# A change to a kernel

A Trainium2 kernel in Tile. Each change is traced through the code before it is run; then its result is given, and at the end why.

## The inputs

From the reference program:

~~~python
D_MODEL = 1024
BATCH = 1
SEQ = 512
DEPTH = 1
CHUNK = 64
EPS = 1e-6
ATT_HEADS = 16
ATT_KV_HEADS = 2
HEAD_DIM = 64
ATT_GROUP = ATT_HEADS // ATT_KV_HEADS
ATT_WIDTH = ATT_HEADS * HEAD_DIM
KV_WIDTH = ATT_KV_HEADS * HEAD_DIM
WINDOW = 128
WINDOW_CHUNKS = WINDOW // CHUNK
KEY_BLOCK = (WINDOW_CHUNKS + 1) * CHUNK
ROPE_DIM = HEAD_DIM // 4
ROPE_THETA = 500000.0
SG_BLOCK = 128
SG_GROUPS = 8
SG_WIDTH = 1024
SG_GROUP_WIDTH = SG_WIDTH // SG_GROUPS
N_BRANCHES = 2
IN_SIZES = [ATT_WIDTH, KV_WIDTH, KV_WIDTH, ATT_WIDTH,
            SG_WIDTH, SG_WIDTH, SG_WIDTH,
            N_BRANCHES * D_MODEL]
IN_WIDTH = int(sum(IN_SIZES))
IN_SPLITS = [int(s) for s in np.cumsum(IN_SIZES)[:-1]]
N_META = 16
D_MIX = D_MODEL
D_POOL = D_MIX // 4
POOL_WINDOWS = (2, 4, 8, 16)
POOL_GROUPS = len(POOL_WINDOWS)
POOL_GW = D_POOL // POOL_GROUPS
D_CONV = D_MIX // 4
CONV_K = 31
D_RNN = D_MIX - D_POOL - D_CONV
RG_HEADS = 8
RG_HD = D_RNN // RG_HEADS
RG_CONV_K = 4
RG_C = 8.0
def setup_inputs(seed=0):
    out = dict(first_inputs(seed))
    for name, value in second_inputs(seed + 1).items():
        if name != "x":
            out[name + "_2"] = value
    return out
def setup_inputs(seed=0):
    import zlib
    import numpy as np
    out = dict(_drawn_inputs(seed))
    spreads = {}
    factors = {'b_merge': 23.925,
     'att_sinks': 48.332,
     'sg_ln_g': 8.0,
     'sg_ln_b': 40.453,
     'convb_dw_b_2': 5.869,
     'convb_ln_g_2': 3.67,
     'convb_ln_b_2': 8.0,
     'rg_b_a_2': 62.499,
     'rg_b_x_2': 42.084,
     'sg_b': 3.02}
    for name, (base, spread) in spreads.items():
        noise = np.random.default_rng([zlib.crc32(name.encode()), seed]).standard_normal(out[name].shape)
        drawn = base * np.exp(spread * noise) if base else spread * noise
        out[name] = __import__('jax').numpy.asarray(drawn.astype(out[name].dtype))
    for name, factor in factors.items():
        out[name] = (out[name] * factor).astype(out[name].dtype)
    return out
~~~

## The kernel

This version passes the check below. Parts that the changes do not touch are left out, as marked.

~~~python
from collections import deque
from contextlib import ExitStack
import numpy as np
import concourse.bass as bass
import concourse.tile as tile
from concourse import mybir
from concourse.masks import make_identity
from concourse._compat import with_exitstack
F32 = mybir.dt.float32
F32R = mybir.dt.float32r
AF = mybir.ActivationFunctionType
ALU = mybir.AluOpType
AX = mybir.AxisListType
PSUM = bass.MemoryType.PSUM
EPS = 1e-6
S = 512
D = 1024
NM = 16
T2 = S + NM
NEG = -1e30
C_BM, C_PS, C_DW, C_DB, C_LG, C_LB, C_RW, C_RB, C_BA, C_BX, C_LAM, C_N = (
    0, 16, 18, 80, 82, 84, 86, 102, 106, 110, 114, 118)
class Weights:
    def __init__(self, nc, pool, chunks):
        self.nc, self.pool, self.chunks = nc, pool, chunks
        self.raw_free = deque(["r0", "r1"])
        self.sets = deque([(pool, "w0"), (pool, "w1")])
        self.raw = {}
        self.ready = {}
        self.retired = set()
        self.n_dma = self.n_split = self.n_get = 0
    def load(self, most=9):
        while self.n_dma < len(self.chunks) and self.raw_free and self.n_dma < most + self.n_get:
            ap, a, b = self.chunks[self.n_dma]
            tag = self.raw_free.popleft()
            t = self.pool.tile([128, a, b], F32, tag=tag, name="raw")
            self.nc.sync.dma_start(out=t, in_=ap)
            self.raw[self.n_dma] = (t, tag)
            self.n_dma += 1
    def split(self):
        nc = self.nc
        _, a, b = self.chunks[self.n_split]
        raw, rtag = self.raw.pop(self.n_split)
        pool, tag = self.sets.popleft()
        t = pool.tile([128, 2, a, b], F32R, tag=tag, name="wsp")
        h = a // 2
        for s in (slice(0, h), slice(h, a)):
            nc.scalar.activation(out=t[:, 0, s, :], in_=raw[:, s, :], func=AF.Copy)
            nc.vector.tensor_tensor(out=t[:, 1, s, :], in0=raw[:, s, :],
                                    in1=t[:, 0, s, :].bitcast(F32), op=ALU.subtract)
        self.raw_free.append(rtag)
        self.ready[self.n_split] = (t, (pool, tag))
        self.n_split += 1
    def pump(self):
        self.load()
        if self.n_split < self.n_dma and self.sets and self.n_split < self.n_get + 3:
            self.split()
            self.load()
    def get(self):
        while self.n_split <= self.n_get:
            self.load()
            self.split()
        i = self.n_get
        self.n_get += 1
        t, key = self.ready.pop(i)
        return t, key
    def release(self, key):
        if key[1] not in self.retired:
            self.sets.append(key)
    def lend(self, tag):
        self.retired.discard(tag)
        self.sets.append((self.pool, tag))
    def retire(self, tag):
        self.retired.add(tag)
        self.sets = deque(k for k in self.sets if k[1] != tag)
@with_exitstack
def two_blocks_kernel(ctx: ExitStack, tc: tile.TileContext, d, out):
    nc = tc.nc
    ctx.enter_context(tc.manual_schedule())
    cp = ctx.enter_context(tc.tile_pool(name="cp", bufs=1))
    sp = ctx.enter_context(tc.tile_pool(name="sp", bufs=1))
    gbp = ctx.enter_context(tc.tile_pool(name="gbp", bufs=2))
    pp = ctx.enter_context(tc.tile_pool(name="pp", bufs=2))
    tfp = ctx.enter_context(tc.tile_pool(name="tfp", bufs=2))
    trp = ctx.enter_context(tc.tile_pool(name="trp", bufs=1))
    sm = ctx.enter_context(tc.tile_pool(name="sm", bufs=4))
    pm = ctx.enter_context(tc.tile_pool(name="pm", bufs=4, space=PSUM))
    pt = ctx.enter_context(tc.tile_pool(name="pt", bufs=2, space=PSUM))
    def slot(i, shape, dt, name):
        return sp.tile(shape, dt, tag=f"S{i}", name=name)
    def bank(shape=(128, 512)):
        return pm.tile(list(shape), F32, tag="mm", name="mm")
    def bank2(shape):
        return pt.tile(list(shape), F32, tag="t2", name="t2")
    act = nc.scalar.activation
    tt = nc.vector.tensor_tensor
    ts = nc.vector.tensor_scalar
    stt = nc.vector.scalar_tensor_tensor
    mm = nc.tensor.matmul
    def f32(ap):
        return ap.bitcast(F32)
    w_in, w_in2 = d["w_in"], d["w_in_2"]
    def ca(w, c, r=0):
        return (w[r:r + 1024, c:c + 256].rearrange("(k p) n -> p k n", p=128), 8, 256)
    def cb(w, c, r=0):
        return [(w[r + 512 * h:r + 512 * h + 512, c:c + 512].rearrange("(k p) n -> p k n", p=128), 4, 512)
                for h in range(2)]
# ... lines 108 to 119 left out
    def c_up(q):
        return [ca(d["w_up_2"], 1024 * q + 256 * i) for i in range(4)]
    def c_dn(q):
        return cb(d["w_down_2"], 0, 1024 * q) + cb(d["w_down_2"], 512, 1024 * q)
    chunks += c_up(0) + c_up(1) + c_dn(0) + c_up(2) + c_dn(1) + c_up(3) + c_dn(2) + c_dn(3)
    W = Weights(nc, sp, chunks)
    pending = []
    now = [0]
    auto = [True]
    def later(fn, n=1, prio=1):
        pending.append((now[0] + n, prio, len(pending), fn))
    def tick():
        now[0] += 1
        due = sorted((e for e in pending if e[0] <= now[0]), key=lambda e: (e[0], e[1], e[2]))
        for e in due:
            pending.remove(e)
        for e in due:
            e[3]()
        if auto[0]:
            W.pump()
    load = nc.sync.dma_start
    xt = slot(2, [128, 4, 1024], F32, "xt")
    for t in range(2):
        load(out=xt[:, t, :], in_=d["x"][t * 128:(t + 1) * 128, :])
    g1 = gbp.tile([128, 1024], F32, tag="gb", name="g1")
    load(out=g1, in_=d["norm_g"].partition_broadcast(128))
    W.load(1)
    for t in range(2, 4):
        load(out=xt[:, t, :], in_=d["x"][t * 128:(t + 1) * 128, :])
    ident = cp.tile([128, 128], F32, name="ident")
    make_identity(nc, ident)
    cols = cp.tile([128, C_N], F32, name="cols")
    cs = gbp.tile([128, 2, 512], F32, tag="gb", name="cs")
    permf = tfp.tile([128, 512], F32, tag="tf", name="permf")
    maskf = pp.tile([128, 1024], F32, tag="p", name="maskf")
    ind = cp.tile([128, 128], F32, name="ind")
    sink = cp.tile([128, 16], F32, name="sink")
    load(out=permf[:, 0:128], in_=d["perm"])
    load(out=cs, in_=d["rope"].rearrange("a p n -> p a n"))
    load(out=maskf[64:66, :], in_=d["maskk"])
    load(out=ind[64:66, :], in_=d["ind"])
# ... lines 161 to 163 left out
    nsink = cp.tile([128, 16], F32, name="nsink")
    nh = cp.tile([128, 1], F32, name="nh")
    nc.gpsimd.memset(nh, -0.5)
    perm = cp.tile([128, 128], F32R, name="perm")
    def rstd_of(ss, n, scale=1.0 / D):
        ms = sm.tile([128, 1], F32, tag="ms", name="ms")
        ts(out=ms[:n], in0=ss, scalar1=scale, scalar2=EPS, op0=ALU.mult, op1=ALU.add)
        rs = sm.tile([128, 1], F32, tag="rs", name="rs")
        nc.gpsimd.tensor_tensor(out=rs[:n], in0=ms[:n], in1=nh[:n], op=ALU.pow)
        return rs
    def rms(x, n, g, dst, junk):
        ss = sm.tile([128, 1], F32, tag="ss", name="ss")
        act(out=junk, in_=x, func=AF.Square, accum_out=ss[:n])
        rs = rstd_of(ss[:n], n)
        stt(out=dst, in0=x, scalar=rs[:n], in1=g[:n], op0=ALU.mult, op1=ALU.mult)
    def tr8(nat, n, hi, lo, c0):
        t2 = bank2([128, 8, 128])
        for k in range(8):
            nc.tensor.transpose(t2[:, k, 0:n], nat[0:n, k * 128:(k + 1) * 128], ident[0:n, 0:n])
        act(out=hi[:, :, c0:c0 + n], in_=t2[:, :, 0:n], func=AF.Copy)
        tt(out=lo[:, :, c0:c0 + n], in0=t2[:, :, 0:n], in1=f32(hi[:, :, c0:c0 + n]), op=ALU.subtract)
    def split2(hi, lo, src, scale=None):
        if scale is None:
            act(out=hi, in_=src, func=AF.Copy)
            tt(out=lo, in0=src, in1=f32(hi), op=ALU.subtract)
        else:
            act(out=hi, in_=src, func=AF.Copy, scale=scale)
            stt(out=lo, in0=src, scalar=scale, in1=f32(hi), op0=ALU.mult, op1=ALU.subtract)
    def mmT(parts, w, m, xh, xl, nk=8, mid=True):
        c = slice(m * 128, m * 128 + 128)
        for k in range(nk):
            for ps, s in parts:
                mm(ps, w[:, 0, k, c], xh[:, k, s], start=(k == 0), stop=False)
                mm(ps, w[:, 0, k, c], xl[:, k, s], start=False, stop=False)
            if mid and k == nk * 3 // 4 - 1:
                tick()
        for k in range(nk):
            for ps, s in parts:
                mm(ps, w[:, 1, k, c], xh[:, k, s], start=False, stop=(k == nk - 1))
    def mmN(ps, w, k0, xh, xl, t, start, stop, nk=4, kk=None):
        c = slice(t * 128, t * 128 + 128)
        ks = list(range(nk)) if kk is None else kk
        for i, k in enumerate(ks):
            mm(ps, xh[:, k0 + k, c], w[:, 0, k, :], start=start and i == 0, stop=False)
            mm(ps, xl[:, k0 + k, c], w[:, 0, k, :], start=False, stop=False)
            mm(ps, xh[:, k0 + k, c], w[:, 1, k, :], start=False, stop=stop and i == len(ks) - 1)
    full = slice(0, 512)
    hT = slot(0, [128, 8, 512], F32R, "hTh"), slot(1, [128, 8, 512], F32R, "hTl")
    for t in range(4):
        rms(xt[:, t, :], 128, g1, xt[:, t, :], slot(3, [128, 1024], F32, "junk"))
    W.pump()
    for t in range(4):
        tr8(xt[:, t, :], 128, hT[0], hT[1], t * 128)
    nc.vector.tensor_copy(perm, permf[:, 0:128])
    ts(out=nsink, in0=sink, scalar1=-1.0, scalar2=None, op0=ALU.mult)
    kt = slot(4, [128, 4096], F32R, "kt")
    KH = kt[:, 0:2048].rearrange("p (g m k) -> p g m k", g=2, m=4)
    KS = kt[:, 2048:3072].rearrange("p (g k) -> p g k", g=2)
    pTl = kt[:, 3072:4096].rearrange("p (b n) -> p b n", b=2)
    vt = slot(7, [128, 4096], F32R, "vt")
    VP = vt[:, 0:3072].rearrange("p (l m g c) -> p l m g c", l=2, m=4, g=2)
    pTh = vt[:, 3072:4096].rearrange("p (b n) -> p b n", b=2)
    for g in range(2):
        nc.vector.tensor_copy(KH[64:66, g, :, :], maskf[64:66, :].rearrange("p (m k) -> p m k", m=4))
    zero = cp.tile([128, 64], F32, name="zero")
    nc.gpsimd.memset(zero, 0.0)
    for c in (0, 128):
        nc.gpsimd.tensor_copy(VP[:, :, :, :, c:c + 64].rearrange("p l m g c -> p (l m g) c"),
                              zero.unsqueeze(1).to_broadcast([128, 16, 64]))
    aT = slot(2, [128, 8, 512], F32, "aT")
    uT = slot(3, [128, 8, 512], F32, "uT")
    hs = {}
    hst = [slot(5 + i, [128, 4, 2, 512], F32R, "hs") for i in range(2)]
    for i in range(2):
        nc.vector.tensor_copy(hst[i][64:66, :, 0, :].rearrange("p s (m q) -> p s m q", m=4),
                              ind[64:66, :].unsqueeze(1).unsqueeze(1).to_broadcast([2, 4, 4, 128]))
    def rope(ps, done):
        qh = trp.tile([128, T2], F32R, tag="qh", name="qh")
        ql = trp.tile([128, T2], F32R, tag="ql", name="ql")
        t1 = tfp.tile([128, 512], F32, tag="tf", name="t1")
        split2(qh[:, full], ql[:, full], ps)
        tt(out=t1, in0=ps, in1=cs[:, 0, :], op=ALU.mult)
        def rot():
            p2 = bank()
            mm(p2, perm, qh[:, full], start=True, stop=False)
            mm(p2, perm, ql[:, full], start=False, stop=True)
            t2 = tfp.tile([128, 512], F32, tag="tf", name="t2")
            tt(out=t2, in0=p2, in1=cs[:, 1, :], op=ALU.mult)
            tt(out=t1, in0=t1, in1=t2, op=ALU.add)
            done(t1)
        later(rot, 2)
    def k_done(t1):
        for g in range(2):
            src = t1[g * 64:g * 64 + 64, :]
            own = KS[g * 64:g * 64 + 64, g, :]
            act(out=own, in_=src, func=AF.Copy)
            if g == 0:
                act(out=KS[64:128, 0, :], in_=src, func=AF.Copy)
        for g in range(2):
            src = t1[g * 64:g * 64 + 64, :]
            own = KS[g * 64:g * 64 + 64, g, :]
            tt(out=KS[0:64, g, :], in0=src, in1=f32(own), op=ALU.subtract)
            act(out=KH[0:64, g, 1:4, 0:128], in_=src[:, 0:384].rearrange("p (m k) -> p m k", m=3), func=AF.Copy)
            act(out=KH[0:64, g, 1:4, 128:256], in_=src[:, 128:512].rearrange("p (m k) -> p m k", m=3), func=AF.Copy)
            act(out=KH[0:64, g, 0, :], in_=src[:, 0:256], func=AF.Copy)
    def q_done(j):
        Q, jj = divmod(j, 2)
        def f(t1):
            h = hs[Q] = hst[Q % 2]
            for par in range(2):
                s = 2 * jj + par
                src = t1[par * 64:par * 64 + 64, :]
                act(out=h[0:64, s, :, :], in_=src.unsqueeze(1).to_broadcast([64, 2, 512]), func=AF.Copy)
                if par:
                    act(out=h[64:128, s, 1, :], in_=src, func=AF.Copy)
                own = h[par * 64:par * 64 + 64, s, 1, :]
                tt(out=h[64:128, s, 1, :], in0=src, in1=f32(own), op=ALU.subtract)
        return f
    def v_tile(ps):
        t1 = tfp.tile([128, 512], F32, tag="tf", name="vT")
        act(out=t1, in_=ps, func=AF.Copy)
        def f():
            p2 = bank([128, 4, 2, 64])
            for m in range(4):
                nc.tensor.transpose(p2[:, m, :, :].rearrange("p g c -> p (g c)"),
                                    t1[:, m * 128:m * 128 + 128], ident)
            split2(VP[:, 0, :, :, 64:128], VP[:, 1, :, :, 64:128], p2)
        later(f, 2)
    def score(Q, m):
        g, h = Q // 2, hs[Q]
        q = slice(m * 128, m * 128 + 128)
        k0 = max(m - 1, 0)
        sc = bank2([128, 4, 256])
        for s in range(4):
            mm(sc[:, s, :], h[0:66, s, 0, q], KH[0:66, g, m, :], start=True, stop=False)
            mm(sc[:, s, :], h[:, s, 1, q], KS[:, g, k0 * 128:k0 * 128 + 256], start=False, stop=True)
        mx = sm.tile([128, 4], F32, tag="mx", name="mx")
        nc.vector.tensor_reduce(out=mx, in_=sc, axis=AX.X, op=ALU.max)
        neg = sm.tile([128, 4], F32, tag="neg", name="neg")
        stt(out=neg, in0=mx, scalar=-0.125, in1=nsink[:, 4 * Q:4 * Q + 4], op0=ALU.mult, op1=ALU.min)
        dsk = sm.tile([128, 4], F32, tag="dsk", name="dsk")
        tt(out=dsk, in0=sink[:, 4 * Q:4 * Q + 4], in1=neg, op=ALU.add)
        p = pp.tile([128, 4, 256], F32, tag="p", name="p")
        den = sm.tile([128, 4], F32, tag="den", name="den")
        es = sm.tile([128, 4], F32, tag="es", name="es")
        nk = 256 if m else 128
        for s in range(4):
            act(out=p[:, s, 0:nk], in_=sc[:, s, 0:nk], func=AF.Exp, scale=0.125, bias=neg[:, s:s + 1],
                accum_out=den[:, s:s + 1])
        act(out=es, in_=dsk, func=AF.Exp)
        tt(out=den, in0=den, in1=es, op=ALU.add)
        rd = sm.tile([128, 4], F32, tag="rd", name="rd")
        nc.vector.reciprocal(out=rd, in_=den)
        for s in range(4):
            ts(out=p[:, s, 0:nk], in0=p[:, s, 0:nk], scalar1=rd[:, s:s + 1], scalar2=None, op0=ALU.mult)
        later(lambda: probT(Q, m, p), 3)
    def probT(Q, m, p):
        nb = 2 if m else 1
        t2 = bank2([128, 2, 512])
        for b in range(nb):
            for s in range(4):
                o = ((s % 2) * 2 + s // 2) * 128
                nc.tensor.transpose(t2[:, b, o:o + 128], p[:, s, b * 128:b * 128 + 128], ident)
        for b in range(nb):
            split2(pTh[:, b, :], pTl[:, b, :], t2[:, b, :])
        later(lambda: pv(Q, m), 2, 0)
    def pv(Q, m):
        g = Q // 2
        k0 = max(m - 1, 0)
        nb = 2 if m else 1
        ps = bank()[:, 0:256]
        n = 6 * nb
        i = 0
        for b in range(nb):
            for par in range(2):
                vs_ = slice(64 - 64 * par, 192 - 64 * par)
                r = slice(par * 256, par * 256 + 256)
                for vl, pr in ((0, pTh), (0, pTl), (1, pTh)):
                    mm(ps, VP[:, vl, k0 + b, g, vs_], pr[:, b, r], start=(i == 0), stop=(i == n - 1))
                    i += 1
        act(out=aT[:, 2 * Q:2 * Q + 2, m * 128:m * 128 + 128],
            in_=ps.rearrange("p (j q) -> p j q", j=2), func=AF.Copy)
    halves = (slice(0, 256), slice(256, 512))
    def projT(w, m, hv=False):
        ps = bank()
        if hv:
            for s in halves:
                mmT([(ps[:, s], s)], w, m, hT[0], hT[1], mid=(s is halves[1]))
        else:
            mmT([(ps, full)], w, m, hT[0], hT[1])
        return ps
    cur = {}
    def unit_q(j):
        if j % 2 == 0:
            cur["w"] = W.get()
        rope(projT(cur["w"][0], j % 2), q_done(j))
        if j % 2:
            W.release(cur["w"][1])
    def unit_u(j):
        if j % 2 == 0:
            cur["w"] = W.get()
        ps = projT(cur["w"][0], j % 2)
        act(out=uT[:, j, :], in_=ps, func=AF.Copy)
        if j % 2:
            W.release(cur["w"][1])
    w, key = W.get()
    rope(projT(w, 0, True), k_done)
    tick()
    v_tile(projT(w, 1))
    W.release(key)
    tick()
    unit_q(0)
    tick()
    unit_q(1)
    tick()
    lam = cols[:, C_LAM:C_LAM + 4]
    sv = cp.tile([128, 8, 4], F32, name="sv")
    nl, e_, z_, z2, po, spl, ncl, cl = (sv[:, i, :] for i in range(8))
    ts(out=nl, in0=lam, scalar1=-1.0, scalar2=None, op0=ALU.mult)
    tt(out=e_, in0=lam, in1=nl, op=ALU.max)
    act(out=e_, in_=e_, func=AF.Exp, scale=-1.0)
    ts(out=z_, in0=e_, scalar1=2.0, scalar2=None, op0=ALU.add)
    nc.vector.reciprocal(out=z_, in_=z_)
    tt(out=z_, in0=z_, in1=e_, op=ALU.mult)
    tt(out=z2, in0=z_, in1=z_, op=ALU.mult)
    ts(out=po, in0=z2, scalar1=1.0 / 19, scalar2=1.0 / 17, op0=ALU.mult, op1=ALU.add)
    for c in (15, 13, 11, 9, 7, 5, 3, 1):
        tt(out=po, in0=po, in1=z2, op=ALU.mult)
        ts(out=po, in0=po, scalar1=1.0 / c, scalar2=None, op0=ALU.add)
    tt(out=po, in0=po, in1=z_, op=ALU.mult)
    ts(out=spl, in0=nl, scalar1=0.0, scalar2=None, op0=ALU.max)
    stt(out=spl, in0=po, scalar=2.0, in1=spl, op0=ALU.mult, op1=ALU.add)
    ts(out=ncl, in0=spl, scalar1=8.0, scalar2=None, op0=ALU.mult)
    ts(out=cl, in0=spl, scalar1=-8.0, scalar2=None, op0=ALU.mult)
# ... lines 398 to 401 left out
    def unit_v(t):
# ... lines 403 to 405 left out
        (w0, k0), (w1, k1) = vp["w"]
        ps = bank()
        mmN(ps, w0, 0, hT[0], hT[1], t, True, False)
        tick()
        mmN(ps, w1, 4, hT[0], hT[1], t, False, True)
        act(out=vp["vg"][:, t, 0:512], in_=ps, func=AF.Copy)
        if t == 3:
            W.release(k0)
            W.release(k1)
    Uq, Uu, Uv = (lambda f: [lambda j=j: f(j) for j in range(8)])(unit_q), \
        (lambda f: [lambda j=j: f(j) for j in range(8)])(unit_u), \
        (lambda f: [lambda j=j: f(j) for j in range(4)])(unit_v)
    fill = Uq[2:4] + Uu[2:4] + Uq[4:6] + Uu[4:6] + Uq[6:8] + Uu[6:8] + Uv
    auto[0] = False
    for Q in range(4):
        for m in range(4):
            score(Q, m)
            W.pump()
            fill.pop(0)()
            tick()
    W.lend("S6")
    auto[0] = True
    gA = gbp.tile([128, 1024], F32, tag="gb", name="gA")
    nc.sync.dma_start(out=gA, in_=d["sg_ln_g"].partition_broadcast(128))
    gB = gbp.tile([128, 1024], F32, tag="gb", name="gB")
    nc.sync.dma_start(out=gB, in_=d["sg_ln_b"].partition_broadcast(128))
    vg = vp["vg"]
    swn = pp.tile([128, 8, 128], F32, tag="p", name="swn")
    nc.sync.dma_start(out=swn, in_=d["sg_w"].rearrange("g i j -> i g j"))
    def ln(t):
        st = sm.tile([128, 2, 6], F32, tag="st", name="st")
        for h in range(2):
            nc.vector.bn_stats(out=st[:, h, :], in_=vg[:, t, h * 512:h * 512 + 512])
        mv = sm.tile([128, 2], F32, tag="mv", name="mv")
        nc.vector.bn_aggr(out=mv, in_=st)
        rs = rstd_of(mv[:, 1:2], 128, 1.0)
        stt(out=vg[:, t, :], in0=vg[:, t, :], scalar=mv[:, 0:1], in1=gA, op0=ALU.subtract, op1=ALU.mult)
        stt(out=vg[:, t, :], in0=vg[:, t, :], scalar=rs, in1=gB, op0=ALU.mult, op1=ALU.add)
    w0, k0 = W.get()
    pss = []
    for t in range(4):
        pss.append(bank())
        mmN(pss[t], w0, 0, hT[0], hT[1], t, True, False)
        act(out=vg[:, t, 0:512], in_=vg[:, t, 0:512], func=AF.Gelu)
        tick()
    W.release(k0)
    w1, k1 = W.get()
    for t in range(4):
        mmN(pss[t], w1, 4, hT[0], hT[1], t, False, True)
        act(out=vg[:, t, 512:1024], in_=pss[t], func=AF.Gelu)
        later(lambda t=t: ln(t))
        tick()
    W.release(k1)
# ... lines 459 to 463 left out
    def sg_wT():
        t2 = bank2([128, 8, 128])
        for g in range(8):
            nc.tensor.transpose(t2[:, g, :], swn[:, g, :], ident)
        act(out=swT[0:64, :, :], in_=t2[0:64, :, :], func=AF.Copy)
        act(out=swT[64:128, :, 64:128], in_=t2[64:128, :, 64:128], func=AF.Copy)
        nc.gpsimd.memset(swT[64:128, :, 0:64], 0.0)
    later(sg_wT, 2)
    for m in range(8):
        act(out=uT[:, m, :], in_=uT[:, m, :], func=AF.Gelu)
    for m in range(8):
        if m % 2 == 0:
            w, key = W.get()
        ps = projT(w, m % 2)
        z = tfp.tile([128, 512], F32, tag="tf", name="zs")
        act(out=z, in_=ps, func=AF.Silu)
        tt(out=uT[:, m, :], in0=uT[:, m, :], in1=z, op=ALU.mult)
# ... lines 481 to 483 left out
    def mix(g):
        ps = bank()
        for n in range(4):
            mm(ps[:, n * 128:n * 128 + 128], vg[:, n, g * 128:g * 128 + 128], swT[:, g, :],
               start=True, stop=True)
        t1 = tfp.tile([128, 512], F32, tag="tf", name="mx")
        tt(out=t1.rearrange("p (n i) -> p n i", n=4), in0=ps.rearrange("p (n i) -> p n i", n=4),
           in1=sgb[:, g, :].unsqueeze(1).to_broadcast([128, 4, 128]), op=ALU.add)
        tt(out=uT[:, g, :], in0=uT[:, g, :], in1=t1, op=ALU.mult)
    ah = slot(4, [128, 8, 512], F32R, "ah")
    al = slot(6, [128, 8, 512], F32R, "al")
    for m in range(8):
        if m % 2 == 0:
            w, key = W.get()
        ps = projT(w, m % 2)
        z = tfp.tile([128, 512], F32, tag="tf", name="za")
        act(out=z, in_=ps, func=AF.Silu)
        tt(out=aT[:, m, :], in0=aT[:, m, :], in1=z, op=ALU.mult)
        split2(ah[:, m, :], al[:, m, :], aT[:, m, :])
        if m % 2:
            W.release(key)
# ... lines 505 to 507 left out
    for m in range(16):
        if m % 2 == 0:
            w, key = W.get()
        ps = projT(w, m % 2)
        act(out=gT[m // 8][:, m % 8, :], in_=ps, func=AF.Sigmoid, bias=cols[:, C_BM + m:C_BM + m + 1])
        if m % 2:
# ... lines 514 to 519 left out
    for m in range(8):
        if m % 2 == 0:
            w, key = W.get()
        ps = bank()
        mmT([(ps, full)], w, m % 2, ah, al)
        tt(out=gT[0][:, m, :], in0=gT[0][:, m, :], in1=ps, op=ALU.mult)
        split2(sh[:, m, :], sl[:, m, :], uT[:, m, :])
        if m % 2:
            W.release(key)
        tick()
    gA = gbp.tile([128, 1024], F32, tag="gb", name="gF")
    nc.sync.dma_start(out=gA, in_=d["final_g"].partition_broadcast(128))
    gB = gbp.tile([128, 1024], F32, tag="gb", name="gM")
# ... lines 533 to 536 left out
    for m in range(8):
        if m % 2 == 0:
            w, key = W.get()
        ps = bank()
        mmT([(ps, full)], w, m % 2, sh, sl)
        y = tfp.tile([128, 512], F32, tag="tf", name="y")
        tt(out=y, in0=gT[1][:, m, :], in1=ps, op=ALU.mult)
        tt(out=y, in0=gT[0][:, m, :], in1=y, op=ALU.add)
        split2(yh[:, m, :], yl[:, m, :], y)
        if m % 2:
            W.release(key)
        tick()
    rt = slot(5, [128, 4096], F32, "rawsm")
    sw = slot(7, [128, 2, 1792], F32R, "sw")
    nc.vector.memset(rt[:, 512:1792], 0.0)
    nc.sync.dma_start(out=rt[:, 0:512].rearrange("p (k n) -> p k n", k=2),
                        in_=d["convb_pw_w_2"].rearrange("(k p) n -> p k n", p=128))
# ... lines 554 to 561 left out
    def two_phase(xh, xl, evict):
        pss = []
        w0, k0 = W.get()
        for t in range(4):
            pss.append(bank())
            mmN(pss[t], w0, 0, xh, xl, t, True, False)
            tick()
        W.release(k0)
        w1, k1 = W.get()
        for t in range(4):
            mmN(pss[t], w1, 4, xh, xl, t, False, True)
            evict(t, 0, pss[t])
            tick()
# ... lines 575 to 577 left out
        for t in range(4):
            ps = bank()
            mmN(ps, w0, 0, xh, xl, t, True, False)
            tick()
            mmN(ps, w1, 4, xh, xl, t, False, True)
            evict(t, 1, ps)
            if t == 3:
# ... lines 585 to 588 left out
    natm = pp.tile([128, 1024], F32, tag="p", name="natm")
    def meta():
        rms(mt[0:NM, :], NM, gB, natm[0:NM, :], rt2[0:NM, :])
        tr8(natm, NM, u2[0], u2[1], 0)
        act(out=sw[:, 0, :], in_=rt[:, 0:1792], func=AF.Copy)
        tt(out=sw[:, 1, :], in0=rt[:, 0:1792], in1=f32(sw[:, 0, :]), op=ALU.subtract)
    later(meta, 4)
    def ev_o(t, half, ps):
        c = slice(half * 512, half * 512 + 512)
        tt(out=h[:, t, c], in0=h[:, t, c], in1=ps, op=ALU.add)
        if half:
            nat = pp.tile([128, 1024], F32, tag="p", name="nat")
            rms(h[:, t, :], 128, gA, h[:, t, :], nat)
            rms(h[:, t, :], 128, gB, nat, nat)
            later(lambda: tr8(nat, 128, u2[0], u2[1], NM + t * 128), 5)
    two_phase(yh, yl, ev_o)
    W.retire("S3")
    W.retire("S3")
    A = slice(0, NM + 256)
    B = slice(NM + 256, T2)
    R = slice(NM, T2)
# ... lines 610 to 613 left out
    nc.gpsimd.memset(glu[:, :, 0:16], 0.0)
    taps = deque()
    def tap(j, hf, k):
        src = glu[:, j, 2 + k + hf * 256:2 + k + hf * 256 + 256]
        dst = acc[:, j, halves[hf]]
        wk = cols[:, C_DW + 31 * j + k:C_DW + 31 * j + k + 1]
        if k == 0:
            ts(out=dst, in0=src, scalar1=wk, scalar2=cols[:, C_DB + j:C_DB + j + 1], op0=ALU.mult, op1=ALU.add)
        else:
            stt(out=dst, in0=src, scalar=wk, in1=dst, op0=ALU.mult, op1=ALU.add)
    for hf in range(2):
        for j in range(2):
            for k in range(31):
                taps.append((j, hf, k))
    def conv(n):
        for _ in range(min(n, len(taps))):
            tap(*taps.popleft())
    def proj2(w, m):
        t2 = bank2([128, 2, 512])
        mmT([(t2[:, 0, 0:272], A), (t2[:, 1, 0:256], B)], w, m, u2[0], u2[1])
        return t2
    wg = W.get(), W.get()
    for s in (A, B):
        n = s.stop - s.start
        for i in range(4):
            ps = bank()[:, 0:n]
            m = i % 2
            mmT([(ps, s)], wg[i // 2][0], m, u2[0], u2[1], mid=False)
            if i < 2:
                act(out=sg[:, m, s], in_=ps, func=AF.Sigmoid)
            else:
                tt(out=glu[:, m, 16 + s.start:16 + s.stop], in0=ps, in1=sg[:, m, s], op=ALU.mult)
            if s is B:
                conv(6)
            tick()
# ... lines 649 to 654 left out
    r0 = slot(6, [128, 2, 4, T2], F32, "r0")
    xc, ra = r0[:, 0], r0[:, 1]
    for j in range(4):
        if j % 2 == 0:
            w, key = W.get()
        t2 = proj2(w, j % 2)
        for i, s in ((0, A), (1, B)):
            n = s.stop - s.start
            act(out=cx[:, j, 4 + s.start:4 + s.stop], in_=t2[:, i, 0:n], func=AF.Copy)
            act(out=xc[:, j, s], in_=t2[:, i, 0:n], func=AF.Identity,
                scale=cols[:, C_RW + 4 * j + 3:C_RW + 4 * j + 4], bias=cols[:, C_RB + j:C_RB + j + 1])
        conv(7)
        for k in range(3):
            stt(out=xc[:, j, :], in0=cx[:, j, 1 + k:1 + k + T2],
                scalar=cols[:, C_RW + 4 * j + k:C_RW + 4 * j + k + 1], in1=xc[:, j, :],
                op0=ALU.mult, op1=ALU.add)
        if j % 2:
            W.release(key)
# ... lines 673 to 675 left out
    def g_split(j):
        xh = trp.tile([128, T2], F32R, tag="qh", name="xh")
        xl = trp.tile([128, T2], F32R, tag="ql", name="xl")
        split2(xh, xl, xc[:, j, :])
        later(lambda: g_mm(j, xh, xl))
    def g_mm(j, xh, xl):
        for c0, cb_, dst in ((512, C_BA, ra), (1024, C_BX, ri)):
            c = slice(c0 + j * 128, c0 + j * 128 + 128)
            t2 = bank2([128, 2, 512])
            for i, s in ((0, A), (1, B)):
                ps = t2[:, i, 0:s.stop - s.start]
                mm(ps, sw[:, 0, c], xh[:, s], start=True, stop=False)
                mm(ps, sw[:, 0, c], xl[:, s], start=False, stop=False)
                mm(ps, sw[:, 1, c], xh[:, s], start=False, stop=True)
                act(out=dst[:, j, s], in_=ps, func=AF.Sigmoid, bias=cols[:, cb_ + j:cb_ + j + 1])
        if j < 3:
            g_split(j + 1)
        else:
            later(rg1)
    def rg1():
        for j in range(4):
            act(out=rm[:, j, :], in_=ra[:, j, :], func=AF.Tanh, scale=ncl[:, j:j + 1])
            act(out=ra[:, j, :], in_=ra[:, j, :], func=AF.Exp, scale=cl[:, j:j + 1])
        for j in (0, 2):
            c = slice(j, j + 2)
            tt(out=ri[:, c, :], in0=ri[:, c, :], in1=xc[:, c, :], op=ALU.mult)
            act(out=xc[:, c, :], in_=ra[:, c, :], func=AF.Square)
            stt(out=rm[:, c, :], in0=xc[:, c, :], scalar=1.0, in1=rm[:, c, :], op0=ALU.add, op1=ALU.mult)
        later(rg2, 2)
    def rg2():
        for j in (0, 2):
            c = slice(j, j + 2)
            act(out=rm[:, c, :], in_=rm[:, c, :], func=AF.Sqrt)
            tt(out=ri[:, c, :], in0=ri[:, c, :], in1=rm[:, c, :], op=ALU.mult)
            for i in (j, j + 1):
                nc.vector.tensor_tensor_scan(out=xc[:, i, :], data0=ra[:, i, :], data1=ri[:, i, :], initial=0.0,
                                             op0=ALU.mult, op1=ALU.add)
    g_split(0)
    cg = []
    for jj in range(2):
        w, key = W.get()
        c = pp.tile([128, 2, 512], F32, tag="p", name="cg")
        cg.append(c)
        for m in range(2):
            ps = bank()
            mmT([(ps, R)], w, m, u2[0], u2[1])
            act(out=c[:, m, :], in_=ps, func=AF.Copy)
            conv(8)
            tick()
# ... lines 725 to 727 left out
    for m in range(2):
        t2 = proj2(w, m)
        for i, s in ((0, A), (1, B)):
            act(out=ppl[:, m, s], in_=t2[:, i, 0:s.stop - s.start], func=AF.Copy)
        if m == 0:
            for j in range(4):
                g = cg[j // 2][:, j % 2, :]
                act(out=g, in_=g, func=AF.Gelu_apprx_tanh)
        else:
            y2 += [slot(0, [128, 8, 512], F32R, "y2h"), slot(1, [128, 8, 512], F32R, "y2l")]
            for j in range(4):
                g = cg[j // 2][:, j % 2, :]
                tt(out=g, in0=g, in1=xc[:, j, R], op=ALU.mult)
                split2(y2[0][:, 4 + j, :], y2[1][:, 4 + j, :], g)
        tick()
    W.release(key)
    def win(dst, src, n, lo_):
        tt(out=dst[:, lo_:T2], in0=src[:, lo_:T2], in1=src[:, lo_ - n:T2 - n], op=ALU.add)
    wa, wb = sg[:, 0, :], sg[:, 1, :]
    def pool_sum(m):
# ... lines 748 to 755 left out
        xh = trp.tile([128, T2], F32R, tag="qh", name="ph")
        xl = trp.tile([128, T2], F32R, tag="ql", name="pl")
        o = tfp.tile([128, 512], F32, tag="tf", name="pooled")
        for e, (s, n) in enumerate(two):
            p0 = slice(64 * e, 64 * e + 64)
            stt(out=o[p0, :], in0=s[p0, R], scalar=1.0 / n, in1=u[p0, R], op0=ALU.mult, op1=ALU.subtract)
        split2(xh[:, full], xl[:, full], o)
        later(lambda: pool_mm(m, xh, xl))
    def pool_mm(m, xh, xl):
        ps = bank()
        c = slice(1536 + m * 128, 1536 + m * 128 + 128)
        mm(ps, sw[:, 0, c], xh[:, full], start=True, stop=False)
        mm(ps, sw[:, 0, c], xl[:, full], start=False, stop=False)
        mm(ps, sw[:, 1, c], xh[:, full], start=False, stop=True)
        split2(y2[0][:, m, :], y2[1][:, m, :], ps, cols[:, C_PS + m:C_PS + m + 1])
    W.lend("S6")
    gA = gbp.tile([128, 1024], F32, tag="gb", name="gL")
    nc.sync.dma_start(out=gA, in_=d["mlp_norm_g_2"].partition_broadcast(128))
    gB = gbp.tile([128, 1024], F32, tag="gb", name="gE")
    nc.sync.dma_start(out=gB, in_=d["final_norm_g_2"].partition_broadcast(128))
    def mm_out(t2, w, k0, t, start, stop):
        c = slice(t * 128, t * 128 + 128)
        for hf in range(2):
            o = t2[:, hf, :]
            n = slice(hf * 512, hf * 512 + 512)
            for k in range(2):
                mm(o, y2[0][:, k0 + k, c], w[:, 0, k, n], start=start and k == 0, stop=False)
                mm(o, y2[1][:, k0 + k, c], w[:, 0, k, n], start=False, stop=False)
                mm(o, y2[0][:, k0 + k, c], w[:, 1, k, n], start=False, stop=stop and k == 1)
    def ln_back(hf, t, xn):
        t2 = cvp[hf]
        for j in range(2):
            nc.tensor.transpose(t2[:, j, t * 128:t * 128 + 128], xn[:, j * 128:j * 128 + 128], ident)
        if t == 1:
            xh = trp.tile([128, 2, 256], F32R, tag="qh", name="sh")
            xl = trp.tile([128, 2, 256], F32R, tag="ql", name="sl")
            for j in range(2):
                a = acc[:, j, halves[hf]]
                act(out=a, in_=t2[:, j, :], func=AF.Silu, scale=cols[:, C_LG + j:C_LG + j + 1],
                    bias=cols[:, C_LB + j:C_LB + j + 1])
                split2(xh[:, j, :], xl[:, j, :], a)
            later(lambda: pw(hf, xh, xl))
    cvp = {}
    def ln_t(hf, t):
        if t == 0:
            cvp[hf] = bank([128, 2, 256])
        pn = bank()[:, 0:256]
        o = hf * 256 + t * 128
        for j in range(2):
            nc.tensor.transpose(pn[:, j * 128:j * 128 + 128], acc[:, j, o:o + 128], ident)
        st = sm.tile([128, 6], F32, tag="st1", name="st1")
        nc.vector.bn_stats(out=st, in_=pn)
        mv = sm.tile([128, 2], F32, tag="mv", name="mv")
        nc.vector.bn_aggr(out=mv, in_=st)
        rs = rstd_of(mv[:, 1:2], 128, 1.0)
        xn = tfp.tile([128, 512], F32, tag="tf", name="xn")[:, 0:256]
        ts(out=xn, in0=pn, scalar1=mv[:, 0:1], scalar2=rs, op0=ALU.subtract, op1=ALU.mult)
        later(lambda: ln_back(hf, t, xn))
    def pw(hf, xh, xl):
        for m in range(2):
            ps = bank()[:, 0:256]
            i = 0
            for j in range(2):
                c = slice(j * 256 + m * 128, j * 256 + m * 128 + 128)
                for wl, x_ in ((0, xh), (0, xl), (1, xh)):
                    mm(ps, sw[:, wl, c], x_[:, j, :], start=(i == 0), stop=(i == 5))
                    i += 1
            split2(y2[0][:, 2 + m, halves[hf]], y2[1][:, 2 + m, halves[hf]], ps)
# ... lines 824 to 827 left out
        t2 = bank2([128, 2, 512])
# ... lines 829 to 839 left out
        tt(out=h[:, t, :], in0=h[:, t, :], in1=t2.rearrange("p a n -> p (a n)"), op=ALU.add)
# ... lines 841 to 850 left out
    def last(t):
        t2 = bank2([128, 2, 512])
        mm_out(t2, wd, 2, t, True, True)
        tt(out=h[:, t, :], in0=h[:, t, :], in1=t2.rearrange("p a n -> p (a n)"), op=ALU.add)
        nat = pp.tile([128, 1024], F32, tag="p", name="nat")
        rms(h[:, t, :], 128, gA, nat, nat)
        return nat
# ... lines 858 to 874 left out
    def up(q):
        fT[q] = tuple(slot(i, [128, 8, 512], F32R, "f") for i in fslots[q])
        fh, fl = fT[q]
        def fin(m, ps):
            r = tfp.tile([128, 512], F32, tag="tf", name="r")
            act(out=r, in_=ps, func=AF.Relu)
            act(out=fh[:, m, :], in_=r, func=AF.Square)
            tt(out=r, in0=r, in1=r, op=ALU.mult)
            tt(out=fl[:, m, :], in0=r, in1=f32(fh[:, m, :]), op=ALU.subtract)
# ... lines 884 to 906 left out
    def down(q):
        fh, fl = fT.pop(q)
        def ev(t, half, ps):
            c = slice(half * 512, half * 512 + 512)
            tt(out=h[:, t, c], in0=h[:, t, c], in1=ps, op=ALU.add)
            if q == 3 and half:
                nat = pp.tile([128, 1024], F32, tag="p", name="nat")
                rms(h[:, t, :], 128, gB, h[:, t, :], nat)
                nc.sync.dma_start(out=out[t * 128:(t + 1) * 128, :], in_=h[:, t, :])
        two_phase(fh, fl, ev)
# ... lines 917 to 929 left out
    rope = np.zeros((2, 128, S), f)
    rope[0] = 1.0
# ... lines 932 to 951 left out
def _cols(a):
    def c(v, n):
        return v.reshape(n, 128).T
    parts = [c(a["b_merge"][0], 16), c(a["pool_scale_2"][0], 2),
             a["convb_dw_w_2"][0].reshape(31, 2, 128).transpose(2, 1, 0).reshape(128, 62),
             c(a["convb_dw_b_2"][0], 2), c(a["convb_ln_g_2"][0], 2), c(a["convb_ln_b_2"][0], 2),
             a["rg_conv_w_2"][0].reshape(4, 4, 128).transpose(2, 1, 0).reshape(128, 16),
             c(a["rg_conv_b_2"][0], 4), c(a["rg_b_a_2"][0], 4), c(a["rg_b_x_2"][0], 4),
             c(a["rg_lambda_2"][0], 4)]
    return np.ascontiguousarray(np.concatenate(parts, axis=1))
_WHOLE = ["x", "norm_g", "w_in", "att_sinks", "sg_w", "sg_b", "sg_ln_g", "sg_ln_b", "w_att_out", "w_sg_out",
          "w_o", "w_in_2", "pool_w_2", "convb_pw_w_2", "rg_w_a_2", "rg_w_x_2", "w_out_2", "mix_norm_g_2",
          "mlp_norm_g_2", "w_up_2", "w_down_2"]
_PLAIN = ["final_g", "meta_tokens_2", "final_norm_g_2"]
def kernel(**inputs):
# ... lines 967 to 976 left out
    for n, v in arrays.items():
        v = np.ascontiguousarray(v)
        feed[f"in_{n}_dram"] = v
        d[n] = nc.dram_tensor(f"in_{n}_dram", v.shape, mybir.dt.from_np(v.dtype), kind="ExternalInput").ap()
    out = nc.dram_tensor("out_0_dram", (1, S, D), F32, kind="ExternalOutput").ap()
# ... lines 982 to 986 left out
~~~

## The check

Each version is built for the chip and then run in the instruction-level simulator with its race detector on. The run must end, and the outputs must be finite and agree with the reference within bounds. A version can fail by a data race, a semaphore race, a deadlock, NaN or inf, wrong values, a read of memory that it has not written, or a refusal by the build. The simulator fills memory that was never written with NaN and refuses most reads of bytes that still belong to an earlier tile. Tile gives a tile its slot at its first write; tiles of one tag take their slots in the order in which the code first writes them, while other ready work may be reordered; a deadlock over slots is found when the kernel is built.

## Change 1, to the kernel above

~~~diff
--- before.py
+++ after.py
@@ -28,6 +28,7 @@
         self.raw = {}
         self.ready = {}
         self.retired = set()
+        self.lows = deque()
         self.n_dma = self.n_split = self.n_get = 0
     def load(self, most=9):
         while self.n_dma < len(self.chunks) and self.raw_free and self.n_dma < most + self.n_get:
@@ -44,13 +45,20 @@
         pool, tag = self.sets.popleft()
         t = pool.tile([128, 2, a, b], F32R, tag=tag, name="wsp")
         h = a // 2
-        for s in (slice(0, h), slice(h, a)):
+        parts = (slice(0, h), slice(h, a))
+        for s in parts:
             nc.scalar.activation(out=t[:, 0, s, :], in_=raw[:, s, :], func=AF.Copy)
-            nc.vector.tensor_tensor(out=t[:, 1, s, :], in0=raw[:, s, :],
-                                    in1=t[:, 0, s, :].bitcast(F32), op=ALU.subtract)
-        self.raw_free.append(rtag)
+        def low():
+            for s in parts:
+                nc.vector.tensor_tensor(out=t[:, 1, s, :], in0=raw[:, s, :],
+                                        in1=t[:, 0, s, :].bitcast(F32), op=ALU.subtract)
+            self.raw_free.append(rtag)
+        self.lows.append(low)
         self.ready[self.n_split] = (t, (pool, tag))
         self.n_split += 1
+    def flush(self):
+        while self.lows:
+            self.lows.popleft()()
     def pump(self):
         self.load()
         if self.n_split < self.n_dma and self.sets and self.n_split < self.n_get + 3:
@@ -58,8 +66,10 @@
             self.load()
     def get(self):
         while self.n_split <= self.n_get:
+            self.flush()
             self.load()
             self.split()
+        self.flush()
         i = self.n_get
         self.n_get += 1
         t, key = self.ready.pop(i)
@@ -135,6 +145,7 @@
             pending.remove(e)
         for e in due:
             e[3]()
+        W.flush()
         if auto[0]:
             W.pump()
     load = nc.sync.dma_start
@@ -209,11 +220,18 @@
             mm(ps, xh[:, k0 + k, c], w[:, 1, k, :], start=False, stop=stop and i == len(ks) - 1)
     full = slice(0, 512)
     hT = slot(0, [128, 8, 512], F32R, "hTh"), slot(1, [128, 8, 512], F32R, "hTl")
-    for t in range(4):
+    def h_norm(t):
         rms(xt[:, t, :], 128, g1, xt[:, t, :], slot(3, [128, 1024], F32, "junk"))
-    W.pump()
-    for t in range(4):
+    def h_tr(t):
         tr8(xt[:, t, :], 128, hT[0], hT[1], t * 128)
+    h_norm(0)
+    h_norm(1)
+    h_tr(0)
+    h_tr(1)
+    W.split()
+    W.flush()
+    h_norm(2)
+    h_norm(3)
     nc.vector.tensor_copy(perm, permf[:, 0:128])
     ts(out=nsink, in0=sink, scalar1=-1.0, scalar2=None, op0=ALU.mult)
     kt = slot(4, [128, 4096], F32R, "kt")
@@ -241,8 +259,9 @@
         qh = trp.tile([128, T2], F32R, tag="qh", name="qh")
         ql = trp.tile([128, T2], F32R, tag="ql", name="ql")
         t1 = tfp.tile([128, 512], F32, tag="tf", name="t1")
-        split2(qh[:, full], ql[:, full], ps)
+        act(out=qh[:, full], in_=ps, func=AF.Copy)
         tt(out=t1, in0=ps, in1=cs[:, 0, :], op=ALU.mult)
+        tt(out=ql[:, full], in0=ps, in1=f32(qh[:, full]), op=ALU.subtract)
         def rot():
             p2 = bank()
             mm(p2, perm, qh[:, full], start=True, stop=False)
@@ -250,22 +269,22 @@
             t2 = tfp.tile([128, 512], F32, tag="tf", name="t2")
             tt(out=t2, in0=p2, in1=cs[:, 1, :], op=ALU.mult)
             tt(out=t1, in0=t1, in1=t2, op=ALU.add)
-            done(t1)
-        later(rot, 2)
+            later(lambda: done(t1), 1, 2)
+        later(rot, 2, 2)
     def k_done(t1):
         for g in range(2):
             src = t1[g * 64:g * 64 + 64, :]
-            own = KS[g * 64:g * 64 + 64, g, :]
-            act(out=own, in_=src, func=AF.Copy)
+            act(out=KS[g * 64:g * 64 + 64, g, :], in_=src, func=AF.Copy)
             if g == 0:
                 act(out=KS[64:128, 0, :], in_=src, func=AF.Copy)
-        for g in range(2):
-            src = t1[g * 64:g * 64 + 64, :]
-            own = KS[g * 64:g * 64 + 64, g, :]
-            tt(out=KS[0:64, g, :], in0=src, in1=f32(own), op=ALU.subtract)
             act(out=KH[0:64, g, 1:4, 0:128], in_=src[:, 0:384].rearrange("p (m k) -> p m k", m=3), func=AF.Copy)
             act(out=KH[0:64, g, 1:4, 128:256], in_=src[:, 128:512].rearrange("p (m k) -> p m k", m=3), func=AF.Copy)
             act(out=KH[0:64, g, 0, :], in_=src[:, 0:256], func=AF.Copy)
+        def low():
+            for g in range(2):
+                r = slice(g * 64, g * 64 + 64)
+                tt(out=KS[0:64, g, :], in0=t1[r, :], in1=f32(KS[r, g, :]), op=ALU.subtract)
+        later(low, 1, 2)
     def q_done(j):
         Q, jj = divmod(j, 2)
         def f(t1):
@@ -276,8 +295,12 @@
                 act(out=h[0:64, s, :, :], in_=src.unsqueeze(1).to_broadcast([64, 2, 512]), func=AF.Copy)
                 if par:
                     act(out=h[64:128, s, 1, :], in_=src, func=AF.Copy)
-                own = h[par * 64:par * 64 + 64, s, 1, :]
-                tt(out=h[64:128, s, 1, :], in0=src, in1=f32(own), op=ALU.subtract)
+            def low():
+                for par in range(2):
+                    s = 2 * jj + par
+                    r = slice(par * 64, par * 64 + 64)
+                    tt(out=h[64:128, s, 1, :], in0=t1[r, :], in1=f32(h[r, s, 1, :]), op=ALU.subtract)
+            later(low, 1, 2)
         return f
     def v_tile(ps):
         t1 = tfp.tile([128, 512], F32, tag="tf", name="vT")
@@ -311,12 +334,15 @@
             act(out=p[:, s, 0:nk], in_=sc[:, s, 0:nk], func=AF.Exp, scale=0.125, bias=neg[:, s:s + 1],
                 accum_out=den[:, s:s + 1])
         act(out=es, in_=dsk, func=AF.Exp)
+        later(lambda: norm(Q, m, p, den, es))
+    def norm(Q, m, p, den, es):
+        nk = 256 if m else 128
         tt(out=den, in0=den, in1=es, op=ALU.add)
         rd = sm.tile([128, 4], F32, tag="rd", name="rd")
         nc.vector.reciprocal(out=rd, in_=den)
         for s in range(4):
             ts(out=p[:, s, 0:nk], in0=p[:, s, 0:nk], scalar1=rd[:, s:s + 1], scalar2=None, op0=ALU.mult)
-        later(lambda: probT(Q, m, p), 3)
+        later(lambda: probT(Q, m, p), 2)
     def probT(Q, m, p):
         nb = 2 if m else 1
         t2 = bank2([128, 2, 512])
@@ -325,8 +351,12 @@
                 o = ((s % 2) * 2 + s // 2) * 128
                 nc.tensor.transpose(t2[:, b, o:o + 128], p[:, s, b * 128:b * 128 + 128], ident)
         for b in range(nb):
-            split2(pTh[:, b, :], pTl[:, b, :], t2[:, b, :])
-        later(lambda: pv(Q, m), 2, 0)
+            act(out=pTh[:, b, :], in_=t2[:, b, :], func=AF.Copy)
+        def low():
+            for b in range(nb):
+                tt(out=pTl[:, b, :], in0=t2[:, b, :], in1=f32(pTh[:, b, :]), op=ALU.subtract)
+            later(lambda: pv(Q, m), 1, 0)
+        later(low)
     def pv(Q, m):
         g = Q // 2
         k0 = max(m - 1, 0)
@@ -367,9 +397,18 @@
         if j % 2:
             W.release(cur["w"][1])
     w, key = W.get()
-    rope(projT(w, 0, True), k_done)
-    tick()
-    v_tile(projT(w, 1))
+    pk, pv_ = bank(), bank()
+    for s in halves:
+        mmT([(pk[:, s], s)], w, 0, hT[0], hT[1], mid=False)
+        if s is halves[0]:
+            h_tr(2)
+            h_tr(3)
+            W.pump()
+        else:
+            rope(pk, k_done)
+            tick()
+        mmT([(pv_[:, s], s)], w, 1, hT[0], hT[1], mid=False)
+    v_tile(pv_)
     W.release(key)
     tick()
     unit_q(0)
~~~

### Trace

1. Hunks in order.
   - `Weights.__init__` adds the `lows` deque.
   - `split` keeps both ACT hi copies. It defers the VectorE subtractions and `raw_free.append(rtag)` into `low()` (tags r0/r1, w0/w1).
   - `flush` is new. `get` calls it and `tick` calls it before `pump`.
   - The four norms and transposes are split into `h_norm`/`h_tr` (S2, S3, hT in S0/S1, "t2" banks). An explicit `W.split()` and `W.flush()` replace a pump.
   - `rope` reorders its three reads of `ps`. `done` moves to a later tick, and `rot` gets priority 2 (tag "tf", bufs=2; qh/ql, bufs=1).
   - `k_done` and `q_done` defer their low subtractions by one tick (KS, hst, and the "tf" tile t1).
   - `score` hands its normalisation to `norm` one tick later (tags p, den, es, rd).
   - `probT` defers the pTl subtraction and then queues `pv` (pt bank, pTh/pTl).
   - The first projections are interleaved by halves (`pk`, `pv_` in "mm"), with fewer ticks.

2. Weights. `W.load(1)` puts chunk 0 in raw r0, so the explicit `W.split()` pops `raw[0]` and takes w0; `W.flush()` then returns r0. Could a matmul read `t[:, 1]` before its low is traced? `get` runs `self.flush()` after its loop, so a set handed out always has its low behind it. Could `split` find no raw? In `get`, the `self.flush()` before `self.load()` returns any held raw tag first. In the first projection, `W.pump()` splits chunk 1 into w1, and the tick after `rope(pk, k_done)` flushes it before `unit_q(0)` gets it.

3. hT. Are columns read before they are written? `mmT([(pk[:, s], s)]...)` with s = 0:256 needs token tiles 0 and 1, traced by `h_tr(0)` and `h_tr(1)`. Columns 256:512 come after `h_tr(2)` and `h_tr(3)`. `aT = slot(2, ...)` is now called before `h_tr(2)` reads xt, but aT's first write is in `pv`, much later, and a slot is given at first write. S3 junk is done before `unit_u` writes uT.

4. `pk` and `pv_` banks. Each half is a complete group before the next group starts in that bank. The second half's first_mm clears bits over the bank but leaves data, as the Trainium skill's PSUM page states, and the first half is never accumulated again. `pk` and `pv_` are separate "mm" slots out of four.

5. Attention timing. Lines 398 to 401 are left out. Since `fill` begins with `Uu[2:4]`, units u0 and u1 must run there, but their exact ticks are unseen. With iteration i starting at tick B+2i: norm at B+2i+1, probT at B+2i+3, its low at B+2i+4, pv at B+2i+5. At B+2i+5, probT of i+1 is also due, but pv has priority 0 and precedes it, so pTh/pTl are read before being overwritten. Live p tiles: p_i lasts until probT, and p_{i+1} is written at B+2i+2, so two slots suffice. The probT bank lives one tick longer, beside one sc bank, which is two of two. For q3 (i=1): rope at B+3, rot B+5, done B+6, low B+7, before score(1,0) at B+8. This ordering closes.

6. Tag "tf", bufs=2. Before the change, one t1 was followed by its t2, and `done(t1)` ran all reads of t1 inside `rot`, before the next rope. Now t1 lives from rope at T through rot T+2, done T+3 and low T+4. From an even q unit to the odd one after it, the next rope is at T+2. The question is whether a third "tf" tile is first written while two are live. By hand:
   - now 0: `rope(pk)` writes t1k; rot due 2. Slots: t1k.
   - tick 1, then `v_tile` writes vT; f due 3. Slots: t1k, vT.
   - tick 2: rot k writes t2k. Both slots are live: t1k for k_done and its low, vT for the transposes in f, traced at tick 3.

7. Is tick 2 a cycle? vT is released by PE transposes. Those sit behind rot k's matmuls and the first six k of `unit_q(0)`, which need w1's hi part, hT and a free bank (pk is already read). None of these depends on VectorE work after t2k's write. So VectorE can wait and PE can run on. With per-engine order this is a stall and not a cycle, though it would already fail if slots could be freed only by earlier code.

8. Continuing.
   - tick 3 (mid `unit_q(0)`): f, then k_done; k low due 4. Then rope q0 writes t1q0 in the slot t2k left; rot q0 due 5.
   - tick 4: k low releases t1k.
   - tick 5 (mid `unit_q(1)`): rot q0 writes t2q0 in that slot and frees it; done q0 due 6. Then rope q1 writes t1q1 there; rot q1 due 7. Slots: t1q0, t1q1.
   - tick 6: done q0 runs its ACT copies and queues low q0, due 7.
   - tick 7: rot q1 and low q0 are both due, both with priority 2.

9. Which runs first at tick 7? The key is `(e[0], e[1], e[2])`, with e[2] = `len(pending)` at append. When rot q1 was queued, pending held only done q0, so its number is 1. When low q0 was queued, done q0 had been removed and pending held only rot q1, so its number is also 1. The sort is stable and pending holds rot q1 first. So rot q1 runs first.

10. rot q1 then issues `tt(out=t2, in0=p2, in1=cs[:, 1, :], op=ALU.mult)`, the first write of t2q1. Its two slots hold t1q1, read by the very next `tt(out=t1, in0=t1, in1=t2...)`, and t1q0, whose last reads are in low q0: `tt(out=h[64:128, s, 1, :], in0=t1[r, :], ...)`. Both the blocked write and the releasing reads are VectorE instructions, and the releasing ones come second. In traced order, t2q1 waits for a slot that only VectorE instructions behind it can free. This tie is met at the first tick after q1, whatever the omitted lines contain.

11. Could the scheduler escape by placing low q0 ahead? It is otherwise ready: its ACT copies precede it. But the kernel enters `tc.manual_schedule()`, whose name and the tick queue indicate that traced order is kept. The Trainium skill does not say how that mode treats a blocked slot. This is the remaining route to a pass.

12. Remaining places. KS and h low subtractions read the same partitions and bytes as before, only later. The `tt` operands in `rope` that read `ps` are one PSUM and one SBUF input each, which is legal. The sm tiles den and es live one tick longer, within four buffers. No race shows: Tile orders the accesses it traces.

13. Weighing. The only fault found is the "tf" tag: three live tiles in two slots, with the release behind the blocked write on one engine. The forecast is that the build reports a slot deadlock. A scheduler that reorders VectorE work under manual scheduling would be the reason for a pass.

Verdict before the run: it deadlocks (chance of passing: 22 in 100).

### Result

The version deadlocked.

~~~text
DeadlockException: Deadlock detected!
Tile t2_483 (needed by I-484, InstTensorTensor from kernel.py::270) is waiting for a slot of tag 'tf' of pool 'tfp' (bufs=2); all of that tag's slots are held by t1_386, t1_425.
Tile raw_623 (needed by I-624, InstDMACopy from kernel.py::38) is waiting for a slot of tag 'r0' of pool 'sp' (bufs=1); all of that tag's slots are held by raw_370.
If the tiles on a line above must be live at the same time, raise bufs= for their tag or give some of them another tag.
  line 1021, in kernel: with tile.TileContext(nc) as tc:
~~~

## Trying a fix

Steps 9 and 10 already found this fault: t2_483 is rot q1's product, t1_386 is q0's and t1_425 is q1's, in tag 'tf' (bufs=2). The wait of raw_623 on raw_370 likely follows. The repair must trace low q0 before rot q1.

~~~diff
--- before.py
+++ after.py
@@ -301,5 +301,5 @@
                     r = slice(par * 64, par * 64 + 64)
                     tt(out=h[64:128, s, 1, :], in0=t1[r, :], in1=f32(h[r, s, 1, :]), op=ALU.subtract)
-            later(low, 1, 2)
+            later(low, 1, 1)
         return f
     def v_tile(ps):
~~~

With priority 1, low q0 precedes rot q1 at tick 7, so VectorE frees a 'tf' slot before t2 needs it. The same order holds for q2/q3, q4/q5 and q6/q7. The low of k is due at tick 4, with no rot due. Each low still follows its ACT copies by one tick, and the probT and sc tiles stay within two banks. A second slot wait that this deadlock hid, or one in left-out lines, is the remaining risk. Chance of passing: 88 in 100.

The patched version passed the check.

The run confirms that `low` traced ahead of the next `rot` ends the wait, that of `raw_623` too; values on a chip stay open, as the patched version was not run on one. The patch cures the fault. "The repair must" is too strong as a general rule: where space allows, a third slot would serve. "stay within two banks" should read two slots, each two banks.

## Why change 1 failed

The rule is that a first write into a full tag waits for the last use of some tile holding a slot; when, for every tile holding one, that use stands behind the write on an engine whose traced order `tc.manual_schedule()` keeps, neither can run. It comes from the message and from the traced order that `tc.manual_schedule()` keeps. Before the change, `done(t1)` ran inside `rot`, so its reads were traced before the next rope.

On a chip. The build stops while the instructions are being ordered, so no program exists and nothing reaches a chip.

The trace in hindsight. Steps 8 to 10 decided it, and the recount agrees.

Step 5 is false in "`fill` begins with `Uu[2:4]`": it begins `Uq[2:4] + Uu[2:4]`. Its "This ordering closes" misses that `low` of q2 and `rot` of q3 are both due at B+5. Step 10 is false in "the first tick after q1": tick 6 is the first after that rope, tick 7 the second. None of these affects the finding.

Step 5 infers from `fill` that units u0 and u1 run in left-out lines. Step 11 left open, as a guess, whether manual scheduling could place `low` earlier; the result settles that it did not. The held `r0` slot was not foreseen.

To carry over. When a change defers the last reads of a rotating tile to later ticks, count that tag's live tiles at each tick and work out tied callbacks by their real sort key. Under `tc.manual_schedule()`, when the tag is full, a first write must not stand ahead, on the same engine, of the uses that free its slot, nor may those uses wait for it through another engine.
